# Moving the first block's gate and shift modulation columns from the matmul path to the vector-accumulated path during the input projections, with the second condition summed by accumulating DMA

A Trainium2 kernel in Tile, reviewed for correctness before it was run.

## The reference

~~~python
import jax, jax.numpy as jnp
from jax import lax
import numpy as np
D_MODEL = 1024
BATCH = 1
SEQ = 128
DEPTH = 2
DEC_BATCH = 1
DEC_SEQ = 512
PAST_LEN = 128
GRID_W = 64
N_AB = (DEPTH + 1) // 2
N_C = DEPTH // 2
MLA_HEADS = 8
QK_NOPE_DIM = 64
QK_ROPE_DIM = 32
V_HEAD_DIM = 64
Q_LORA_RANK = 384
KV_LORA_RANK = 256
ROPE_BASE = 10000.0
ROPE_AXIS_DIM = QK_ROPE_DIM // 2
Q_BLOCK = 128
ATTN_SCALE = (QK_NOPE_DIM + QK_ROPE_DIM) ** -0.5
GMLP_GROUPS = 8
GMLP_CHUNK = 128
GMLP_WIDTH = D_MODEL // 2
GMLP_GROUP_DIM = GMLP_WIDTH // GMLP_GROUPS
QA_END = Q_LORA_RANK
KVA_END = QA_END + KV_LORA_RANK
KPE_END = KVA_END + QK_ROPE_DIM
IN_AB = KPE_END + 2 * GMLP_WIDTH
MIX_AB = MLA_HEADS * V_HEAD_DIM + GMLP_WIDTH
POOL_WINDOWS = (2, 4, 8, 16)
POOL_GROUP_DIM = D_MODEL // len(POOL_WINDOWS)
D_FF = 4 * D_MODEL
N_MOD = 6
EPS = 1e-6
kernel_name = 'hybrid_mla_gmlp_pool_diffusion_step'
def rms_norm(x, g):
    x32 = x.astype(jnp.float32)
    y = x32 * lax.rsqrt(jnp.mean(x32 * x32, axis=-1, keepdims=True) + EPS)
    return (y * g.astype(jnp.float32)).astype(x.dtype)
def axial_angles(n_tokens):
    rows = n_tokens // GRID_W
    row = jnp.repeat(jnp.arange(rows), GRID_W).astype(jnp.float32)
    col = jnp.tile(jnp.arange(GRID_W), rows).astype(jnp.float32)
    inv = ROPE_BASE ** (-jnp.arange(0, ROPE_AXIS_DIM, 2, dtype=jnp.float32) / ROPE_AXIS_DIM)
    return jnp.stack([row[:, None] * inv, col[:, None] * inv], axis=1)
def apply_axial_rope(x, ang):
    B, T, H, _ = x.shape
    F = QK_ROPE_DIM // 4
    xr = x.reshape(B, T, H, 2, 2, F)
    x1, x2 = xr[..., 0, :], xr[..., 1, :]
    cos = jnp.cos(ang)[:, None].astype(x.dtype)
    sin = jnp.sin(ang)[:, None].astype(x.dtype)
    out = jnp.stack([x1 * cos - x2 * sin, x2 * cos + x1 * sin], axis=-2)
    return out.reshape(x.shape)
def mla_attention(q_nope, q_pe, k_nope, k_pe, v):
    B, T, H, _ = q_nope.shape
    nb = T // Q_BLOCK
    qn = q_nope.reshape(B, nb, Q_BLOCK, H, QK_NOPE_DIM).swapaxes(0, 1)
    qp = q_pe.reshape(B, nb, Q_BLOCK, H, QK_ROPE_DIM).swapaxes(0, 1)
    def block(args):
        qn_b, qp_b = args
        s = (jnp.einsum('bqhd,bkhd->bhqk', qn_b, k_nope)
             + jnp.einsum('bqhd,bkd->bhqk', qp_b, k_pe))
        p = jax.nn.softmax(s.astype(jnp.float32) * ATTN_SCALE, axis=-1).astype(v.dtype)
        return jnp.einsum('bhqk,bkhd->bqhd', p, v)
    o = lax.map(block, (qn, qp))
    return o.swapaxes(0, 1).reshape(B, T, H * V_HEAD_DIM)
def chunk_gmlp(u, v, v_g, w_s, b_s):
    B, T, _ = v.shape
    vn = rms_norm(v, v_g).reshape(B, T // GMLP_CHUNK, GMLP_CHUNK, GMLP_GROUPS, GMLP_GROUP_DIM)
    s = jnp.einsum('gpq,bnqgc->bnpgc', w_s, vn) + b_s.T[:, :, None]
    return u * s.reshape(B, T, GMLP_WIDTH)
def mixer_ab(h, w_in, q_a_g, kv_a_g, w_q_b, w_kv_b, v_g, w_s, b_s, w_out, ang, ctx_ckv, ctx_kpe):
    B, T, _ = h.shape
    z = h @ w_in
    q_a, kv_a, k_pe = z[..., :QA_END], z[..., QA_END:KVA_END], z[..., KVA_END:KPE_END]
    uv = jax.nn.gelu(z[..., KPE_END:])
    q = (rms_norm(q_a, q_a_g) @ w_q_b).reshape(B, T, MLA_HEADS, QK_NOPE_DIM + QK_ROPE_DIM)
    q_nope, q_pe = q[..., :QK_NOPE_DIM], q[..., QK_NOPE_DIM:]
    c_kv = rms_norm(kv_a, kv_a_g)
    if ang is None:
        keys_ckv, keys_kpe = c_kv, k_pe
    else:
        q_pe = apply_axial_rope(q_pe, ang)
        k_pe_rot = apply_axial_rope(k_pe[:, :, None, :], ang)[:, :, 0, :]
        keys_ckv = jnp.concatenate([ctx_ckv, c_kv], axis=1)
        keys_kpe = jnp.concatenate([ctx_kpe, k_pe_rot], axis=1)
    L = keys_ckv.shape[1]
    kv = (keys_ckv @ w_kv_b).reshape(B, L, MLA_HEADS, QK_NOPE_DIM + V_HEAD_DIM)
    k_nope, v = kv[..., :QK_NOPE_DIM], kv[..., QK_NOPE_DIM:]
    attn = mla_attention(q_nope, q_pe, k_nope, keys_kpe, v)
    gm = chunk_gmlp(uv[..., :GMLP_WIDTH], uv[..., GMLP_WIDTH:], v_g, w_s, b_s)
    out = jnp.concatenate([attn, gm], axis=-1) @ w_out
    return out, c_kv, k_pe
def pool_mixer(h, w_pool, scale):
    B, T, _ = h.shape
    h32 = h.astype(jnp.float32)
    cs = jnp.concatenate([jnp.zeros_like(h32[:, :1]), jnp.cumsum(h32, axis=1)], axis=1)
    t = jnp.arange(T)
    outs = []
    for gi, w in enumerate(POOL_WINDOWS):
        sl = slice(gi * POOL_GROUP_DIM, (gi + 1) * POOL_GROUP_DIM)
        start = jnp.clip(t - w // 2, 0, T)
        end = jnp.clip(t + w // 2, 0, T)
        cnt = (end - start).astype(jnp.float32)[None, :, None]
        mean = (cs[:, end, sl] - cs[:, start, sl]) / cnt
        outs.append((mean - h32[..., sl]).astype(h.dtype) @ w_pool[gi])
    return jnp.concatenate(outs, axis=-1) * scale
def squared_relu_mlp(h, w1, w2):
    a = jax.nn.relu(h @ w1)
    return (a * a) @ w2
def trunk(x, cond, ang, ctx_ckv, ctx_kpe, w_mod, b_mod, norm1_g, norm2_g, w_in_ab, q_a_g, kv_a_g,
          w_q_b, w_kv_b, gmlp_v_g, w_spatial, b_spatial, w_out_ab, w_pool, pool_scale,
          w_ff1, w_ff2, final_g):
    ckv_list, kpe_list = [], []
    for l in range(DEPTH):
        mod = (jax.nn.silu(cond) @ w_mod[l] + b_mod[l]).reshape(-1, 1, N_MOD * D_MODEL)
        sh1, sc1, g1, sh2, sc2, g2 = jnp.split(mod, N_MOD, axis=-1)
        h = rms_norm(x, norm1_g[l]) * (1 + sc1) + sh1
        if l % 2 == 0:
            i = l // 2
            c_ckv = None if ang is None else ctx_ckv[:, i]
            c_kpe = None if ang is None else ctx_kpe[:, i]
            mix, ckv, kpe = mixer_ab(h, w_in_ab[i], q_a_g[i], kv_a_g[i], w_q_b[i], w_kv_b[i],
                                     gmlp_v_g[i], w_spatial[i], b_spatial[i], w_out_ab[i],
                                     ang, c_ckv, c_kpe)
            if ang is None:
                ckv_list.append(ckv)
                kpe_list.append(kpe)
        else:
            mix = pool_mixer(h, w_pool[l // 2], pool_scale[l // 2])
        x = x + g1 * mix
        h = rms_norm(x, norm2_g[l]) * (1 + sc2) + sh2
        x = x + g2 * squared_relu_mlp(h, w_ff1[l], w_ff2[l])
    return rms_norm(x, final_g), ckv_list, kpe_list
def setup_inputs(seed: int = 0) -> dict:
    key = jax.random.key(seed)
    ks = jax.random.split(key, 26)
    f32 = jnp.float32
    def nrm(k, shape, scale):
        return jax.random.normal(k, shape, f32) * scale
    def gain(k, shape):
        return 1.0 + 0.02 * jax.random.normal(k, shape, f32)
    D = D_MODEL
    return {
        'x_prompt': nrm(ks[0], (BATCH, SEQ, D), 1.0),
        'x_sample': nrm(ks[1], (DEC_BATCH, DEC_SEQ, D), 1.0),
        'cache_ckv': nrm(ks[2], (DEC_BATCH, N_AB, PAST_LEN, KV_LORA_RANK), 1.0),
        'cache_kpe': nrm(ks[3], (DEC_BATCH, N_AB, PAST_LEN, QK_ROPE_DIM), 1.0),
        'c': nrm(ks[4], (DEC_BATCH, D), 1.0),
        'c_ctx': nrm(ks[5], (D,), 1.0),
        'w_mod': nrm(ks[6], (DEPTH, D, N_MOD * D), 0.5 * D ** -0.5),
        'b_mod': nrm(ks[7], (DEPTH, N_MOD * D), 0.02),
        'norm1_g': gain(ks[8], (DEPTH, D)),
        'norm2_g': gain(ks[9], (DEPTH, D)),
        'w_in_ab': nrm(ks[10], (N_AB, D, IN_AB), D ** -0.5),
        'q_a_g': gain(ks[11], (N_AB, Q_LORA_RANK)),
        'kv_a_g': gain(ks[12], (N_AB, KV_LORA_RANK)),
        'w_q_b': nrm(ks[13], (N_AB, Q_LORA_RANK, MLA_HEADS * (QK_NOPE_DIM + QK_ROPE_DIM)), Q_LORA_RANK ** -0.5),
        'w_kv_b': nrm(ks[14], (N_AB, KV_LORA_RANK, MLA_HEADS * (QK_NOPE_DIM + V_HEAD_DIM)), KV_LORA_RANK ** -0.5),
        'gmlp_v_g': gain(ks[15], (N_AB, GMLP_WIDTH)),
        'w_spatial': nrm(ks[16], (N_AB, GMLP_GROUPS, GMLP_CHUNK, GMLP_CHUNK), GMLP_CHUNK ** -0.5),
        'b_spatial': gain(ks[17], (N_AB, GMLP_GROUPS, GMLP_CHUNK)),
        'w_out_ab': nrm(ks[18], (N_AB, MIX_AB, D), MIX_AB ** -0.5),
        'w_pool': nrm(ks[19], (N_C, len(POOL_WINDOWS), POOL_GROUP_DIM, POOL_GROUP_DIM), POOL_GROUP_DIM ** -0.5),
        'pool_scale': gain(ks[20], (N_C, D)),
        'w_ff1': nrm(ks[21], (DEPTH, D, D_FF), D ** -0.5),
        'w_ff2': nrm(ks[22], (DEPTH, D_FF, D), D_FF ** -0.5),
        'final_g': gain(ks[23], (D,)),
    }
def reference(x_prompt, x_sample, cache_ckv, cache_kpe, c, c_ctx, w_mod, b_mod, norm1_g, norm2_g,
              w_in_ab, q_a_g, kv_a_g, w_q_b, w_kv_b, gmlp_v_g, w_spatial, b_spatial, w_out_ab,
              w_pool, pool_scale, w_ff1, w_ff2, final_g):
    y_prompt, ckv_list, kpe_list = trunk(
        x_prompt, c_ctx, None, None, None, w_mod, b_mod, norm1_g, norm2_g, w_in_ab, q_a_g, kv_a_g,
        w_q_b, w_kv_b, gmlp_v_g, w_spatial, b_spatial, w_out_ab, w_pool, pool_scale,
        w_ff1, w_ff2, final_g)
    new_ckv = jnp.stack(ckv_list, axis=1)
    new_kpe = jnp.stack(kpe_list, axis=1)
    ang = axial_angles(x_sample.shape[1])
    y_sample, _, _ = trunk(
        x_sample, c, ang, cache_ckv, cache_kpe, w_mod, b_mod, norm1_g, norm2_g, w_in_ab, q_a_g, kv_a_g,
        w_q_b, w_kv_b, gmlp_v_g, w_spatial, b_spatial, w_out_ab, w_pool, pool_scale,
        w_ff1, w_ff2, final_g)
    return (y_prompt, y_sample, new_ckv, new_kpe)
_first_inputs = setup_inputs
def setup_inputs(seed=0):
    import zlib
    import numpy as np
    out = dict(_first_inputs(seed))
    spreads = {}
    factors = {'cache_ckv': 8.0,
     'cache_kpe': 8.0,
     'norm1_g': 3.017,
     'norm2_g': 21.001,
     'q_a_g': 27.112,
     'kv_a_g': 26.987,
     'gmlp_v_g': 94.52,
     'b_spatial': 98.148,
     'pool_scale': 151.017,
     'final_g': 24.822}
    for name, (base, spread) in spreads.items():
        noise = np.random.default_rng([zlib.crc32(name.encode()), seed]).standard_normal(out[name].shape)
        drawn = base * np.exp(spread * noise) if base else spread * noise
        out[name] = __import__('jax').numpy.asarray(drawn.astype(out[name].dtype))
    for name, factor in factors.items():
        out[name] = (out[name] * factor).astype(out[name].dtype)
    return out
_narrow_inputs = setup_inputs
def setup_inputs(seed=0):
    out = dict(_narrow_inputs(seed))
    wider = {'gmlp_v_g': 3.53, 'b_spatial': 3.49, 'pool_scale': 6.18, 'final_g': 3.27}
    for name, times in wider.items():
        mean = out[name].mean()
        out[name] = (mean + times * (out[name] - mean)).astype(out[name].dtype)
    return out
_drawn_inputs = setup_inputs
def setup_inputs(seed=0):
    import zlib
    import numpy as np
    out = dict(_drawn_inputs(seed))
    spreads = {}
    factors = {}
    for name, (base, spread) in spreads.items():
        noise = np.random.default_rng([zlib.crc32(name.encode()), seed]).standard_normal(out[name].shape)
        drawn = base * np.exp(spread * noise) if base else spread * noise
        out[name] = __import__('jax').numpy.asarray(drawn.astype(out[name].dtype))
    for name, factor in factors.items():
        out[name] = (out[name] * factor).astype(out[name].dtype)
    return out
~~~

## The kernel before

This version passed the check below.

Parts that the change does not touch are left out, as marked.

~~~python
from contextlib import ExitStack
import numpy as np
import concourse.bass as bass
import concourse.tile as tile
from concourse import mybir
from concourse._compat import with_exitstack
from concourse.masks import make_identity
F32 = mybir.dt.float32
F32R = mybir.dt.float32r
AF = mybir.ActivationFunctionType
ALU = mybir.AluOpType
AX = mybir.AxisListType
PSUM = bass.MemoryType.PSUM
DRAM = bass.MemoryType.DRAM
D = 1024
KD = D // 128
NS, NP = 512, 128
T = NS + NP
NT = T // 128
NH = 8
NOPE, ROPE, VD = 64, 32, 64
RQ, RKV = 384, 256
GW = 512
FF = 4096
FB = 4
NFB = FF // (128 * FB)
PAST = 128
NKEY = PAST + T
EPS = 1e-6
EARLY = 2
EARLY_AT = 0
WO_J = 3
WO_N = 6
WO_B = 3
WO_P = (1, 3, 5, 7)
WO_D = ((0, 6), (6, 2)), ((0, 2), (2, 2), (4, 2), (6, 2))
SCALE = float((NOPE + ROPE) ** -0.5)
PAD = 8
HW = 344
RAWB = 5
POOL_AT = 6
FSTEP = (2, 0, 2, 1, 1, 1, 1, 1)
ZPOOL = 2
FIRST = True
YOUT = (
# ... lines 46 to 48 left out
FPOOL = (0,)
MID = {6: (2, 1, 0, 3)}
WIDE = (1, 2), (4, 4)
NLAST = 1
LAST_N = 6
LAST_K = (4, 5)
STEPS = (4,) * 8
TURNS = '11w', 'w', '10', 'w01', '0w1', '01110', '11W11', '1', 'w0101', 'w1', '', '1', '', '11111', '111', '', '0w'
VM_LAG = 3, 4
AHEAD = (4, 4), (1, 1, 1, 1, 1, 1, 2)
SPLIT = 3
SLOW = "ws", "wkv"
VM_AT = 11, 64
KV_LAG = 1
KV_AT = {0: 0, 2: 1, 4: 3, 6: 5, 7: 7}
UK = 192
QSTEP = 1, 1, 1, 1, 1, 1, 1, 1
ZSTEP = {'v': (2, 2, 2, 2, 2, 2, 2, 2), 'u': (2, 2, 2, 2, 2, 2, 2, 2)}
UCP = 1
MODS = (), (), ()
VLATE = 2
VPOOL = 3, 4
U_ROWS = tuple((k, 2) for k in range(0, KD, 2))
NKV = RKV + ROPE + UK
IN = RQ + RKV + ROPE + 2 * GW
def segs(c):
    out = []
    if c[0] < NS:
        out.append((c[0], min(c[1], NS), 0))
    if c[1] > NS:
        out.append((max(c[0], NS), c[1], 1))
    return out
def run_gen(g):
# ... lines 82 to 88 left out
class Background:
    def __init__(self):
        self.q = []
    def add(self, g):
        self.q.append(g)
    def step(self, n=1):
        while n > 0 and self.q:
            try:
                if next(self.q[0]) == "stop":
                    return
                n -= 1
# ... lines 100 to 104 left out
class Slots:
    def __init__(self, pools):
        self.free = [p for p, n in pools for _ in range(n)]
    def take(self, shape, dtype):
        p = self.free.pop(0)
        return p, p.tile(shape, dtype, tag="w", name="w")
class Weights:
    def __init__(self, nc, raw):
        self.nc, self.raw = nc, raw
        self.items, self.loaded, self.done = [], 0, 0
        self.raw_live, self.raw_cap, self.tiles, self.of = 0, RAWB, {}, {}
        self.raws = {}
        self.slots = None
        self.caps = {}
        self.lo = nc.vector
        self.own = {}
        self.hold = None
        self.slow = ()
        self.later, self.skip = [], False
        self.keep, self.second = {}, None
        self.lag, self.lagging = [], False
    def add(self, key, loads, size, use=None):
        self.items.append((key, loads, size, use))
    def full(self, key):
        return not self.slots.free and not (key[0] == "w1s" and self.second)
    def half(self, key):
        if self.second:
# ... lines 132 to 140 left out
    def loads(self):
        while self.loaded < len(self.items):
            key, loads, size, use = self.items[self.loaded]
            self.raw_cap = self.caps.get(key, self.raw_cap)
            if self.raw_live + len(loads) > self.raw_cap:
                return
            ts = []
            for src, shape in loads:
                t = self.raw.tile([128, 1024], F32, tag="raw", name="raw")
                n = int(np.prod(shape))
                v = t[:, 0:n]
                if len(shape) == 2:
                    v = v.rearrange("p (k n) -> p k n", k=shape[0])
                self.nc.sync.dma_start(out=v, in_=src)
                ts.append(t)
            self.raw_live += len(loads)
            self.raws[self.loaded] = ts
            self.loaded += 1
    def pump(self, n=1):
# ... lines 160 to 162 left out
        while n > 0 and self.done < len(self.items):
            self.lows()
            key, loads, size, use = self.items[self.done]
            own = self.own.get(key)
            if (use is None or key[0] == "w1s") and own is None and self.full(key) or key == self.hold:
                return
            self.loads()
            if self.done not in self.raws:
                return
            ts = self.raws.pop(self.done)
            if use is None:
                if own is None:
                    self.of[key], w = self.slots.take([128, 2, 1024], F32R)
                else:
# ... lines 177 to 179 left out
                self.nc.scalar.activation(out=hi, in_=r, func=AF.Copy)
                eng = self.nc.gpsimd if key[0] in self.slow else self.lo
                if eng is None:
                    self.nc.scalar.activation(out=lo, in_=hi.bitcast(F32), func=AF.Copy, scale=-1.0)
                    src, shape = loads[0]
                    if len(shape) == 2:
                        lo = lo.rearrange("p (k n) -> p k n", k=shape[0])
                    self.nc.gpsimd.dma_start(out=lo, in_=src, accum_op=ALU.add)
                else:
                    self.lag.append(
                        lambda: eng.tensor_tensor(out=lo, in0=r, in1=hi.bitcast(F32), op=ALU.subtract)
                    )
                self.tiles[key] = w
                rest = None
            else:
                rest = use(ts)
            self.done += 1
            for f in self.later:
                f[0] -= 1
            self.flush(0)
            if rest:
                self.skip = False
                d = self.done
                self.pump()
                rest()
                self.skip = self.done > d
            n_raw = self.keep.pop(key, len(loads))
            self.lag.append(lambda: self.used(n_raw))
            if not self.lagging:
                self.lows()
# ... lines 210 to 222 left out
    def need(self, key):
        while key not in self.tiles:
            self.skip = False
            d = self.done
            self.pump(1)
            assert self.done > d, (key, self.items[self.done][0])
            self.lows()
        if self.lag and key == self.items[self.done - 1][0]:
            self.lows()
        return self.tiles[key]
    def free(self, key):
        del self.tiles[key]
        if key in self.of:
            p = self.of.pop(key)
            if isinstance(p, tuple):
                p, users, o = p
                users[0] -= 1
                if users[0] or o == 0:
                    return
            self.slots.free.append(p)
@with_exitstack
def body(ctx, tc, a):
# ... lines 245 to 250 left out
    def pool(name, bufs, side=None, space=None):
        kw = {"reuse_waits": "tile"}
        if side:
            kw["side"] = side
        if space is not None:
            kw["space"] = space
        s = ExitStack()
        p = s.enter_context(tc.tile_pool(name=name, bufs=bufs, **kw))
        return p, s
    const, s_const = pool("const", 1)
    hp, s_hp = pool("hp", 16)
    xp, s_xp = pool("xp", 2)
    rawp, s_raw = pool("rawp", RAWB)
    sc, s_sc = pool("sc", 5)
    dr, s_dr = pool("dr", 1, space=DRAM)
    psa, s_psa = pool("psa", 1, space=PSUM)
# ... lines 267 to 271 left out
    NV = a["vecs"].shape[1]
    vecs = const.tile([128, NV], F32, name="vecs")
    cvec = const.tile([128, KD, 2], F32, name="cvec")
    nc.scalar.dma_start(out=cvec, in_=a["cvec"])
    nc.scalar.dma_start(out=vecs, in_=a["vecs"])
    ident = const.tile([128, 128], F32, name="ident")
    make_identity(nc, ident)
    ones = const.tile([128, 1], F32, name="ones")
    nc.gpsimd.memset(ones, 1.0)
    eps = const.tile([128, 1], F32, name="eps")
    nc.gpsimd.memset(eps, EPS)
    V = {}
    o = 0
# ... lines 285 to 291 left out
    sl = const.tile([128, KD, 2], F32, name="sl")
# ... lines 293 to 295 left out
    cs = const.tile([128, KD, 32], F32, name="cs")
    nc.gpsimd.memset(cs, 0.0)
    vec.tensor_tensor(out=cs[:, :, 0:2], in0=cvec, in1=sl, op=ALU.mult)
    modc = {}
    mod_ps = {}
    def mod_use(l, g, k):
        def use(ts):
            if k == 0:
                mod_ps[l, g] = psa.tile([128, 512], F32, tag="mod", name="mod_ps")
# ... lines 305 to 314 left out
            if k == KD - 1:
                row = sc.tile([128, 512], F32, tag="modrow", name="modrow", bufs=1)
                vec.tensor_copy(row, mod_ps.pop((l, g)))
                mods_due.append(lambda: mod_end(l, g, row))
        return use
    mods_due = []
    def mod_end(l, g, row):
        pt = psa.tile([128, 4, 4, 32], F32, tag="mod", name="mod_pt")
# ... lines 323 to 326 left out
        m = const.tile([128, 4, 4, 2], F32, name=f"mod{l}{g}")
# ... lines 328 to 335 left out
    def mod_done(l, j, m):
        modc[l, j] = m
        if j == 1 or j == 4:
            gain = V["n1" if j == 1 else "n2", l]
            s = const.tile([128, 8, 2], F32, name=f"s{l}{j}")
# ... lines 341 to 345 left out
        if l == 1 and j == 2:
            gp = const.tile([128, 8, 2], F32, name="gp")
# ... lines 348 to 352 left out
    sel = const.tile([128, 2], F32, name="sel")
    b1 = const.tile([128, KD], F32, name="b1")
    mod0_ps = psa.tile([128, 512], F32, tag="mod", name="mod0_ps")
    mod0_row = sc.tile([128, 512], F32, tag="modrow", name="mod0_row", bufs=1)
    dummy = const.tile([128, 1], F32, name="dummy")
    sh0 = const.tile([128, KD, 2], F32, name="sh0")
    s0 = const.tile([128, KD, 2], F32, name="s0")
# ... lines 360 to 376 left out
    def mod0_cols(f, p):
# ... lines 378 to 386 left out
        )
    def add_mod(l, g, ks=range(KD)):
        for k in ks:
            w = a["w_mod"][l, k * 128:(k + 1) * 128, :]
            st.add(
                ("mod", l, g, k),
                [(w[:, g * 2048 + h * 1024:g * 2048 + (h + 1) * 1024], (1024,)) for h in range(2)],
                0,
                mod_use(l, g, k),
            )
    one = cs.rearrange("p k n -> p (k n)")[:, 31:63]
    nc.gpsimd.memset(one[:, 0:1], 1.0)
    def vmod_use(l, j, k):
        def use(ts):
            if k == 0:
                mod_ps[l, j] = [rawp.tile([128, 1024], F32, tag="raw", name=f"acc{c}") for c in range(2)]
            acc, raw = mod_ps[l, j], ts[0]
            w = [cs[:, k, c:c + 1] for c in range(2)]
            if k == 0:
                vec.tensor_scalar(out=acc[0], in0=raw, scalar1=w[0], scalar2=None, op0=ALU.mult)
            else:
                vec.scalar_tensor_tensor(out=acc[0], in0=raw, scalar=w[0], in1=acc[0], op0=ALU.mult, op1=ALU.add)
            if k == KD - 1:
                st.later += [[VM_LAG[0], lambda: vmod_sum(l, j)], [VM_LAG[1], lambda: vmod_end(l, j)]]
            def rest():
                act(out=raw if k else acc[1], in_=raw, func=AF.Copy, scale=w[1])
                if k:
                    nc.gpsimd.tensor_tensor(out=acc[1], in0=acc[1], in1=raw, op=ALU.add)
            return rest
        return use
    def vmod_sum(l, j):
        acc = mod_ps.pop((l, j))
        ps = psa.tile([128, 512], F32, tag="mod", name="mod_ps")
        for q in range(4):
            mm(
                ps[32 * q:32 * q + 32, :], lhsT=one, rhs=acc[q % 2][:, 512 * (q // 2):512 * (q // 2) + 512],
                start=True, stop=True, tile_position=(0, 32 * q),
            )
        row = sc.tile([128, 512], F32, tag="modrow", name="modrow", bufs=1)
        vec.tensor_copy(row, ps)
        mod_ps[l, j] = row
    def vmod_end(l, j):
        row = mod_ps.pop((l, j))
        pt = psa.tile([128, 4, 4, 32], F32, tag="mod", name="vmod_pt")
        for i in range(4):
            nc.tensor.transpose(pt[:, i, :, :].rearrange("p q n -> p (q n)"), row[:, tok(i)], ident)
        m = const.tile([128, 8, 2], F32, name=f"mod{l}{j}")
        for h in range(2):
            b = V["b_mod", l][:, 8 * j + 4 * h:8 * j + 4 * h + 4]
            vec.tensor_tensor(
                out=m[:, 4 * h:4 * h + 4, :], in0=pt[:, :, 2 * h:2 * h + 2, 0],
                in1=b.unsqueeze(2).to_broadcast([128, 4, 2]), op=ALU.add,
            )
        mod_done(l, j, m)
    def vmods(l):
        for j in range(6):
            for k in range(KD):
                w = a["w_mod"][l, k * 128:(k + 1) * 128, j * 1024:(j + 1) * 1024]
                yield ("mod", l, j, k), [(w, (1024,))], 0, vmod_use(l, j, k)
            yield None
    def tok(t):
        return slice(t * 128, (t + 1) * 128)
    def rows(w, k0, nk, c0, n):
        return w[k0 * 128:(k0 + nk) * 128, c0:c0 + n].rearrange("(k p) n -> p k n", p=128)
    w_in = a["w_in"]
    kv_k = {0: 1, 1: 2, 3: 2, 5: 2, 7: 1}
    for f in range(KD):
        st.add(("mod0", f), [(a["w_m0"][f, h], (1024,)) for h in range(2)], 0, lambda ts, f=f: mod0_rows(ts, f))
        if f in KV_AT:
            k0 = KV_AT[f]
            nk = kv_k[k0]
            st.add(("kv", k0), [(rows(w_in, k0, nk, RQ, NKV), (nk, NKV))], nk * NKV)
    for k in range(0, KD, 2):
        st.add(("qa", k), [(rows(w_in, k, 2, 0, RQ), (2, RQ))], 2 * RQ)
    for k in range(0, KD, 2):
        st.add(("v", k), [(rows(w_in, k, 2, IN - GW, GW), (2, GW))], 1024)
    for k, n in U_ROWS:
        st.add(("u", k), [(rows(w_in, k, n, RQ + NKV, GW - UK), (n, GW - UK))], n * (GW - UK))
    for k in range(3):
        st.add(("wq", k), [(a["w_qx"][k * 128:(k + 1) * 128, :], (1024,))], 1024)
    st.add(("ws",), [(a["w_sp"], (1024,))], 1024)
    for k in range(2):
        st.add(("wkv", k), [(a["w_kvx"][k * 128:(k + 1) * 128, :], (1024,))], 1024)
    add_mod(0, 1)
    add_mod(0, 2)
    st.hold = ("mod", 0, 1, 0)
    wo_k = (0, 4, 1, 5, 2, 6, 7, 3)
    for k in wo_k:
        st.add(("wo", k), [(a["w_out"][k * 128:(k + 1) * 128, :], (1024,))], 1024)
    W1 = set()
    def add_w1(l, b):
        k = 0
        while k < KD:
            n = 1 if (l, b) == (0, 0) and k < 4 else 2
            W1.add(("w1", l, b, k))
            st.add(("w1", l, b, k), [(rows(a["w_ff1"][l], k, n, b * 512, 512), (n, 512))], n * 512)
            k += n
    def w1s_use(l, b, p, i):
        def use(ts):
# ... lines 486 to 492 left out
            todo = {0: (g0, f0, g0, ALU.subtract), 1: (g0, g1, g0, ALU.subtract), 2: (f0, g0, f0, ALU.add),
                    4: (g0, f1, g0, ALU.subtract)}.get(i)
            def lows():
                vec.tensor_tensor(out=w[:, 1], in0=src, in1=w[:, 0].bitcast(F32), op=ALU.subtract)
                if todo:
                    vec.tensor_tensor(out=todo[0], in0=todo[1], in1=todo[2], op=todo[3])
            st.lag.append(lows)
        return use
    fast = {}
# ... lines 502 to 516 left out
    add_w1(0, 0)
    vm = vmods(1)
    for b in range(1, NFB + 1):
        n0 = len(st.items)
        if b < NFB:
            add_w1(0, b)
        add_w2(0, b - 1)
        ws, st.items[n0:] = st.items[n0:], []
        for i, w in enumerate(ws):
            st.items.append(w)
            v = next(vm, None) if VM_AT[0] <= 8 * b + i < VM_AT[1] else None
            if v:
                st.items.append(v)
                st.caps.setdefault(v[0], RAWB - 2)
    add_w1(1, 0)
    add_w1(1, 1)
# ... lines 533 to 536 left out
    def new_x():
        hs = [xp.tile([128, 4, T], F32, tag="X", name=f"x{i}") for i in range(2)]
# ... lines 539 to 544 left out
    ssx = const.tile([128, NT], F32, name="ssx")
    wkv_t = [right0.tile([128, 2, 1024], F32R, name=f"wkv{k}") for k in range(2)]
    tq = right.tile([128, 2, T], F32, name="tq")
    junk = tq.rearrange("p a t -> p (a t)")[:, 0:1024]
    xr = right.tile([128, KD, T], F32, tag="vn", name="xr")
    xts = xr.rearrange("p k t -> p (k t)").rearrange("p (t n) -> p t n", t=NT)
    for t in range(NT):
        xt = xts[:, t, :]
        nc.sync.dma_start(out=xt, in_=a["x"][tok(t), :])
        act(out=junk, in_=xt, func=AF.Square, accum_out=ssx[:, t:t + 1])
        for q in range(2):
            pt = psp.tile([128, 4, 128], F32, tag="z", name="xt_ps")
# ... lines 557 to 560 left out
    def rsqrt_cols(ss, n, dim, nm, scale=1.0):
        y, t, v = (sc.tile([128, 8], F32, tag="m", name=nm + i, bufs=10)[:, 0:n] for i in "ytv")
# ... lines 563 to 571 left out
    def subtiles(c):
        n = c[1] - c[0]
        out = [(o, 0) for o in range(0, n - 127, 128)]
        if n % 128:
            out.append((n - 128, 128 - n % 128))
        return out
    def spread(R, y, c):
# ... lines 579 to 583 left out
    class Norm:
        n_made = 0
        def __init__(self, x, c, eng=None, first=0):
            self.x, self.c, self.n = x, c, c[1] - c[0]
            self.eng = eng or nc.gpsimd
            self.wait, self.pairs = [], None
            self.first = first
# ... lines 591 to 593 left out
            self.psum = lambda: psa.tile([128, 512], F32, tag="a", name="R_ps")
        def new(self, nm):
            return sc.tile([128, 328], F32, tag="n", name=nm)[:, 0:self.n]
        def square(self, k):
            if self.pairs is None:
                q = self.new("sq")
            else:
                if self.seen % 2 == 0:
                    self.pairs.append(new_hc("sq").bitcast(F32))
                q = self.pairs[-1][:, self.seen % 2, 0:self.n]
            act(out=q, in_=self.x[k][:, self.c[0]:self.c[1]], func=AF.Square)
            self.add()
            self.seen += 1
            if self.seen == 1:
                self.acc = q
            elif self.seen <= KD - NLAST:
                self.wait.append(q)
                if self.eng is nc.gpsimd or self.seen <= self.first:
                    self.add()
            else:
                self.last.append(q)
        def add(self):
            eng = nc.gpsimd if self.seen <= self.first else self.eng
            for q in self.wait:
                eng.tensor_tensor(out=self.acc, in0=self.acc, in1=q, op=ALU.add)
            self.wait = []
        def rest(self):
# ... lines 621 to 623 left out
            ps = self.psum()
            cols = ps[:, 400:400 + len(sub)]
            for j, (o, _) in enumerate(sub):
                for i, q in enumerate([self.acc] + self.last):
                    mm(cols[:, j:j + 1], lhsT=q[:, o:o + 128], rhs=ones, start=(i == 0), stop=(i == len(self.last)))
            y = rsqrt_cols(cols, len(sub), D, self.nm)
            self.R = ps[:, 0:self.n]
            yield "stop"
            spread(self.R, y, self.c)
            yield
    def new_hc(nm):
        return hp.tile([128, 2, HW], F32R, tag="h", name=nm)
    def new_h(nm):
        return hp.tile([128, T], F32R, tag="h", name=nm)
    def norm_h(N, s, sh, H):
# ... lines 639 to 641 left out
        for k in range(KD + 1):
            if k < KD:
                t = N.new("ht")
                ts.append(t)
                H.append(new_hc(f"h{k}"))
                for c0, c1, m in segs(c):
                    v = slice(c0 - c[0], c1 - c[0])
# ... lines 649 to 672 left out
    Rx = psa.tile([128, 512], F32, tag="a", name="Rx_ps")
    spread(Rx, rx, (0, NS))
    misc = psp.tile([128, 512], F32, tag="z", name="misc_ps")
    spread(misc[:, 0:NP], rx[:, 4:], (NS, T))
    H = [(new_h(f"hh{k}"), new_h(f"hl{k}")) for k in range(KD)]
# ... lines 678 to 699 left out
    def z_block(nm, items, n, pre=None):
        ps = [psp.tile([128, 512], F32, tag="z", name=f"{nm}_ps") for _ in range(NT)]
        for k0, nk in items:
# ... lines 703 to 713 left out
                        k == KD - 1,
                    )
                    if t == 2:
                        bg.step(ZSTEP[nm][k])
            st.free((nm, k0))
            if k0 != items[-1][0]:
                st.pump(2)
        return ps
    gkv = right.tile([128, RKV], F32, name="gkv")
    kcs = right.tile([128, 2, NS // 128, ROPE], F32, name="kcs")
    kpe = right.tile([128, 6, ROPE], F32, name="kpe")
    ps_kv = [psp.tile([128, 512], F32, tag="z", name="kv_ps") for _ in range(NT)]
    def kv_step(k):
# ... lines 727 to 757 left out
    kvt = right.tile([128, 6 * (RKV + 128) + NT * UK], F32, tag="vn", name="kvt")
# ... lines 759 to 761 left out
    xs = dr.tile([128, KD, T], F32, name="xs")
# ... lines 763 to 765 left out
    gv = right.tile([128, GW], F32, name="gv")
# ... lines 767 to 775 left out
    sskv = const.tile([128, NT], F32, name="sskv")
    def kv_post():
        nc.sync.dma_start(out=a["new_kpe"], in_=kpe[:, NT, :])
        rot = sc.tile([128, 328], F32, tag="n", name="rot")[:, 0:256].rearrange("p (a t f) -> p a t f", a=2, t=4)
# ... lines 780 to 786 left out
        for i in range(4):
            nc.gpsimd.tensor_copy(kvt[:, :, RKV + i * ROPE:RKV + (i + 1) * ROPE], kpe)
        for t in range(NT):
            junk = sc.tile([128, 328], F32, tag="n", name="junk")
            act(out=junk[:, 0:RKV], in_=kvt[:, 1 + t, 0:RKV], func=AF.Square, accum_out=sskv[:, t:t + 1])
        yield
        rkv = rsqrt_cols(sskv, NT, RKV, "rkv")
        yield
        for t in range(NT):
            v = kvt[:, 1 + t, 0:RKV]
            vec.scalar_tensor_tensor(out=v, in0=v, scalar=rkv[:, t:t + 1], in1=gkv, op0=ALU.mult, op1=ALU.mult)
        nc.gpsimd.dma_start(out=a["new_ckv"], in_=kvt[:, NT, 0:RKV])
        yield
        yield
        yield
    ckvT = [right0.tile([128, 3, NKEY], F32R, name=f"ckvT{i}") for i in range(2)]
    def ckv_post():
        for j in range(6):
            p = psa.tile([128, 3, 128], F32, tag=("a", "mod")[j % 2], name="ckvT_ps")
# ... lines 806 to 813 left out
    qaT = [right.tile([128, 3, T], F32R, name=f"qaT{i}") for i in range(2)]
    ps_qa = {(m, c): psp.tile([128, 512], F32, tag="z", name="qa_ps") for m in range(3) for c in C0}
    for k0 in range(0, KD, 2):
        w = st.need(("qa", k0))
        for k in (k0, k0 + 1):
            o = (k - k0) * RQ
            for m in range(3):
# ... lines 821 to 826 left out
                        k == KD - 1,
                    )
                if m != 1:
                    bg.step()
        st.free(("qa", k0))
        if k0 < KD - 2:
            st.pump(2)
    bg.drain()
    ug = [xp.tile([128, NT, GW], F32, tag="X", name=f"ug{i}") for i in range(2)]
    ssq = ug[0].rearrange("p t n -> p (t n)")[:, 0:T]
    qs = ug[1].rearrange("p t n -> p (t n)")[:, 0:3 * T].rearrange("p (m n) -> p m n", m=3)
    for m in range(3):
        for c in C0:
            dst, p = qs[:, m, c[0]:c[1]], ps_qa[m, c][:, 0:c[1] - c[0]]
            if c is C0[0]:
                act(out=dst, in_=p, func=AF.Copy)
            else:
                vec.tensor_copy(dst, p)
    def qa_post():
        for m in range(3):
            g = V["q_a_g"][:, m:m + 1]
            act(out=qaT[0][:, m, :], in_=qs[:, m, :], func=AF.Copy, scale=g)
            if m:
                act(out=xsq, in_=qs[:, m, :], func=AF.Square)
                nc.gpsimd.tensor_tensor(out=ssq, in0=ssq, in1=xsq, op=ALU.add)
            else:
                act(out=ssq, in_=qs[:, m, :], func=AF.Square)
            vec.scalar_tensor_tensor(
                out=qaT[1][:, m, :], in0=qs[:, m, :], scalar=g, in1=qaT[0][:, m, :].bitcast(F32),
# ... lines 856 to 859 left out
        p = psa.tile([128, 512], F32, tag="a", name="ssq_ps")
# ... lines 861 to 864 left out
        for c, j0 in (((0, NS), 0), ((NS, T), 4)):
            R = psa.tile([128, 512], F32, tag="a", name="Rq_ps")[:, 0:c[1] - c[0]]
# ... lines 867 to 870 left out
            yield "stop"
    xsq = ug[0].rearrange("p t n -> p (t n)")[:, T:2 * T]
    bg.add(qa_post())
    ps_v = z_block("v", [(k, 2) for k in range(0, KD, 2)], GW)
    bg.drain()
    ssv = const.tile([128, NT], F32, name="ssv")
    for t in range(NT):
        act(out=ug[1][:, t, :], in_=ps_v[t], func=AF.Gelu_apprx_tanh)
    act(out=ug[0][:, :, 0:UK], in_=u0, func=AF.Gelu_apprx_tanh)
    vn = right.tile([128, 2, NT, GW], F32R, tag="vn", name="vn")
    def v_post():
        for t in range(NT):
            junk = sc.tile([128, 512], F32, tag="modrow", name="junk5", bufs=1)
            act(out=junk, in_=ug[1][:, t, :], func=AF.Square, accum_out=ssv[:, t:t + 1])
            yield
        rv_ = rsqrt_cols(ssv, NT, GW, "rv")
        yield
        for t in range(NT):
            if t == VLATE:
                act(out=dummy, in_=eps, func=AF.Gelu_apprx_tanh)
                yield "late"
            v = ug[1][:, t, :]
            vec.scalar_tensor_tensor(out=v, in0=v, scalar=rv_[:, t:t + 1], in1=gv, op0=ALU.mult, op1=ALU.mult)
            hi, lo = vn[:, 0, t, :], vn[:, 1, t, :]
            act(out=hi, in_=v, func=AF.Copy)
            (nc.gpsimd if t in VPOOL else vec).tensor_tensor(out=lo, in0=v, in1=hi.bitcast(F32), op=ALU.subtract)
            yield
    vp = v_post()
    bg.add(until(vp, "late"))
    ps_u = z_block("u", U_ROWS, GW - UK)
    for t in range(NT):
        if t < UCP:
            vec.tensor_copy(ug[0][:, t, UK:GW], ps_u[t][:, 0:GW - UK])
        else:
            act(out=ug[0][:, t, UK:GW], in_=ps_u[t][:, 0:GW - UK], func=AF.Gelu_apprx_tanh)
    if UCP:
        act(out=ug[0][:, 0:UCP, UK:GW], in_=ug[0][:, 0:UCP, UK:GW], func=AF.Gelu_apprx_tanh)
    bg.drain()
    bg.add(vp)
# ... lines 910 to 914 left out
    for h in range(NH):
        q = (new_h(f"qh{h}"), new_h(f"ql{h}"))
        Q.append(q)
        for c in C0:
            n = c[1] - c[0]
            p = psp.tile([128, 512], F32, tag="z", name="q_ps")[:, 0:n]
# ... lines 921 to 929 left out
            t = sc.tile([128, 328], F32, tag="n", name="qt")[:, 0:n]
# ... lines 931 to 940 left out
    wkv = [st.need(("wkv", k)) for k in range(2)]
    st.hold = "wo", wo_k[0]
    ws = st.need(("ws",))
    for g in range(8):
        p = psp.tile([128, NT, 64], F32, tag="z", name="gm_ps")
        mm3(
            p,
            (ws[:, 0, tok(g)], ws[:, 1, tok(g)]),
            (vn[:, 0, :, g * 64:(g + 1) * 64], vn[:, 1, :, g * 64:(g + 1) * 64]),
            True,
            True,
        )
        u = ug[0][:, :, g * 64:(g + 1) * 64]
        vec.scalar_tensor_tensor(out=u, in0=p, scalar=V["b_s"][:, g:g + 1], in1=u, op0=ALU.add, op1=ALU.mult)
        if g in MODS[0]:
# ... lines 956 to 960 left out
    kT = [kvp.tile([128, NH, NKEY], F32R, name=f"kT{i}") for i in range(2)]
    vv = kvp.tile([128, 6, NH, VD], F32, name="vv")
    for i in range(2):
        ev = kT[i].rearrange("p (a b) n -> p a b n", b=2)
        nc.gpsimd.dma_start(
            out=ev[64:128, :, 0, :], in_=ckvT[i][64:128, 2, :].unsqueeze(1).to_broadcast([64, NH // 2, NKEY])
        )
        nc.gpsimd.dma_start(
            out=ev[0:64, :, 1, :], in_=ckvT[i][0:64, 2, :].unsqueeze(1).to_broadcast([64, NH // 2, NKEY])
        )
    for hp_ in range(NH // 2):
        for c0 in (0, 384):
            p = psp.tile([128, 512], F32, tag="z", name="kT_ps")[:, 0:384]
# ... lines 974 to 982 left out
            for e in range(2):
                r = slice(64 * e, 64 * e + 64)
                hi, lo = (t[r, 2 * hp_ + e, c0:c0 + 384] for t in kT)
                act(out=hi, in_=p[r, :], func=AF.Copy)
                now.append((lo, p[r, :], hi))
            late(*now)
            if hp_ * 2 + c0 // 384 in MODS[1]:
                st.pump()
    for j in range(6):
        p = psp.tile([128, 512], F32, tag="z", name="v_ps")
# ... lines 993 to 1014 left out
    PT = [at.tile([128, 4, 5, 128], F32, name="PT0"), xp.tile([128, 4, 5, 128], F32, tag="X", name="PT1")]
    PTp = rawp.tile([128, 2, 128], F32, tag="raw", name="PTp")
    O, G = {}, {}
# ... lines 1018 to 1021 left out
    def scores(i):
# ... lines 1023 to 1025 left out
        ps = ps_s.tile([128, 2, 512], F32, tag="s", name="s_ps")
# ... lines 1027 to 1045 left out
    def maxima(i):
# ... lines 1047 to 1050 left out
        m = sc.tile([128, 8], F32, tag="m", name="m", bufs=10)
# ... lines 1052 to 1058 left out
    def exps(i):
# ... lines 1060 to 1063 left out
        P = at.tile([128, 5 * 128], F32, tag="P", name="P", bufs=4)
        if kind == "s":
            act(
                out=P.rearrange("p (a b) -> p a b", a=2), in_=v, func=AF.Exp, bias=m[:, 0:1],
                accum_out=m[:, 2:3],
            )
        else:
            for e in range(2):
                act(
                    out=P[:, e * 128:(e + 1) * 128], in_=v[:, e, :], func=AF.Exp, bias=m[:, e:e + 1],
                    accum_out=m[:, 2 + e:3 + e],
                )
        cell[i] = (P, m)
    def scale(i):
# ... lines 1078 to 1084 left out
        for e in range(n):
            Pe = P[:, e * w:(e + 1) * w]
            nc.gpsimd.tensor_scalar(
                out=Pe, in0=Pe, scalar1=m[:, 4 + e:5 + e], scalar2=1.0, op0=ALU.mult, op1=ALU.mult
            )
# ... lines 1090 to 1094 left out
    def t_bank():
        if st.items[st.done][0][0] == "mod":
            return ps_t.tile([128, 512], F32, tag="t", name="t_ps")
        n_t[0] += 1
        if n_t[0] % 3:
            return ps_t.tile([128, 512], F32, tag="t", name="t_ps")
        return psa.tile([128, 512], F32, tag="mod", name="t_ps")
    def transposes(i):
        kind, h, t = steps[i]
        todo = []
        if kind == "s":
            P = cell.pop(i)[0]
            part = PT[h % 2].rearrange("p t j n -> p (t j n)")
            for j in range(5):
# ... lines 1109 to 1112 left out
                if b % 4 == 3:
                    v = slice((b - 3) * 128, (b + 1) * 128)
                    todo.append((part[:, v], cell["pt"]))
            return todo
        pt = t_bank()
        if kind == "p":
            P = cell.pop(i)[0]
# ... lines 1120 to 1156 left out
    def values(i, now):
        kind, h, t = steps[i]
        if kind == "s" and h % 2 and t == 3:
            ps = psa.tile([128, 512], F32, tag="a", name="o_ps")
# ... lines 1161 to 1168 left out
        elif kind == "g":
            ps = psa.tile([128, 512], F32, tag="mod" if h == NH // 2 - 1 else "a", name="op_ps")
# ... lines 1171 to 1178 left out
    WO_AT = n_st + EARLY_AT
# ... lines 1180 to 1221 left out
    for k in range(4):
        st.own["w1", 0, 0, k] = lambda: fa.tile([128, 2, 512], F32R, tag="aa", name="w1h")
# ... lines 1224 to 1237 left out
    def bank(nm, n):
        return psm.tile([128, 512], F32, tag="m", name=nm)[:, 0:n]
    OG = [O[k] if k < 4 else G[k - 4] for k in range(8)]
    H = [[], []]
    for ci, c in enumerate(C0):
        n = c[1] - c[0]
        N = Norm(x, c)
# ... lines 1245 to 1269 left out
    def mlp(l, C, H, lead, CL, per_d, per_c, mid, tick=None, turn=None, seven=False):
        A = {}
# ... lines 1272 to 1288 left out
        def square_relu(b, f, pss):
            if (b, f) not in A:
                A[b, f] = fa.tile([128, 2, T], F32R, tag="aa", name="aa")
            aa = A[b, f]
            r = fr.tile([128, 2, 344], F32, tag="r", name="r").rearrange("p a n -> p (a n)")
# ... lines 1294 to 1320 left out
        B = {}
        def sums(k, where):
            n = C[0][1]
            q, s = (fr.tile([128, 2, HW], F32, tag="r", name=f"ts{i}")[:, :, 0:n] for i in range(2))
# ... lines 1325 to 1361 left out
        def up7(b, p):
# ... lines 1363 to 1380 left out
            for j in (f, g):
                A[b, j] = fa.tile([128, 2, T], F32R, tag="aa", name="aa")
                rs[j] = fr.tile([128, 2, HW], F32, tag="r", name="r").rearrange("p a n -> p (a n)")
            def new(nm):
                return sc.tile([128, 328], F32, tag="n", name=nm)[:, 0:n]
# ... lines 1386 to 1467 left out
        def room(k):
# ... lines 1469 to 1473 left out
            if k == 2:
                cell["room"] = [fa.tile([128, 2, T], F32R, tag="aa", name="room") for _ in range(3)]
# ... lines 1476 to 1573 left out
    cnt = const.tile([128, 4, 4, 8], F32, name="cnt")
    nc.gpsimd.dma_start(out=cnt, in_=a["cnt"])
    norms = {}
    G_ORDER, POOL_ORDER = (3, 2, 1, 0), (2, 1, 0, 3)
    HALO = 16
# ... lines 1579 to 1586 left out
    def pool_h(ci):
        N = norms[C0[ci]]
# ... lines 1589 to 1602 left out
    def keep():
        n = C0[0][1]
        row = sc.tile([128, 512], F32, tag="modrow", name="halo", bufs=1)
# ... lines 1606 to 1608 left out
    def next_h():
        for g in G_ORDER:
            hg[1, g] = fa.tile([128, 2, 344], F32, tag="aa", name=f"hh{g}")
# ... lines 1612 to 1614 left out
    def windows(ci, g, eng):
        c = C1[ci]
        W = 2 << g
        j0 = pcol(ci, c[0]) - W // 2
        L = pcol(ci, c[1] - 1) + W // 2 - j0
# ... lines 1620 to 1624 left out
        while w < W:
# ... lines 1626 to 1628 left out
            else:
                nxt = fr.tile([128, 2, 344], F32, tag="r", name="win")[:, :, 0:L]
# ... lines 1631 to 1634 left out
    def pool_diff(ci, g):
        c = C1[ci]
        W = 2 << g
        src = cell.pop(("win", g)) if g else None
        p0 = pcol(ci, c[0])
        L = pcol(ci, c[1] - 1) + 1 - p0
# ... lines 1641 to 1682 left out
    def final_tile(t, fg):
        y = rawp.tile([128, D], F32, tag="raw", name="y")
        ss = sc.tile([128, 8], F32, tag="m", name="ssy", bufs=10)
# ... lines 1686 to 1706 left out
    LT = (T // 128 - 2, T // 128 - 1)
    LB = ((0, 4), (4, 6), (6, 8))
    def last_tiles(d):
        if d == 0:
            cell["y"] = [rawp.tile([128, D], F32, tag="raw", name="y") for _ in LT]
            cell["yp"] = {}
            cell["ssl"] = sc.tile([128, 8], F32, tag="m", name="ssl", bufs=10)
        todo = {3: (0, 1), 4: (2, 3), 6: (4, 5), 7: (6, 7)}.get(d, ())
        ss = cell["ssl"].rearrange("p (t n) -> p t n", t=2)
        for k in todo:
            if k % 4 == 0:
                cell["yp"][k // 4] = [psa.tile([128, 512], F32, tag=g, name="y_ps") for g in ("a", "mod")]
            for i, t in enumerate(LT):
                nc.tensor.transpose(cell["yp"][k // 4][i][:, tok(k % 4)], x[k][:, tok(t)], ident)
            for n, (k0, k1) in enumerate(LB):
                if k != k1 - 1:
                    continue
                for i in range(2):
# ... lines 1725 to 1727 left out
                    if n < ZPOOL:
                        junk = fr.tile([128, 2, 344], F32, tag="r", name="junk6").rearrange("p a n -> p (a n)")
# ... lines 1730 to 1736 left out
    def last_out():
        ss = cell["ssl"].rearrange("p (t n) -> p t n", t=2)
        sums = sc.tile([128, 8], F32, tag="m", name="sums", bufs=10)[:, 0:2]
# ... lines 1740 to 1763 left out
    def final(c):
        if c[0] == 0:
            fg = rawp.tile([128, D], F32, tag="raw", name="fg")
# ... lines 1767 to 1773 left out
    def pool_mm(ci, N, gs=POOL_ORDER):
        c = C1[ci]
        p0 = pcol(ci, c[0])
        L = pcol(ci, c[1] - 1) + 1 - p0
# ... lines 1778 to 1789 left out
    N = {}
# ... lines 1791 to 1830 left out
    H = H1
# ... lines 1832 to 1880 left out
def kernel(**inputs):
# ... lines 1882 to 1923 left out
    for n in arrays:
        arrays[n] = np.ascontiguousarray(arrays[n])
        a[n] = nc.dram_tensor(n, arrays[n].shape, mybir.dt.from_np(arrays[n].dtype), kind="ExternalInput").ap()
    for n, shape in outs.items():
        a[n] = nc.dram_tensor(n, shape, F32, kind="ExternalOutput").ap()
# ... lines 1929 to 1939 left out
~~~

## The change

Sixteen of the layer-0 modulation weight rows, for the attention gate and the MLP shift, are now streamed between the qa, v and u projection weights, so that attention has only eight modulation items left to pump. They reuse the layer-1 scheme: the Vector engine accumulates one condition and ScalarE scales rows for the other. That second sum moves from a GpSimd add to an accumulating DMA. Keys and tile names become distinct, consecutive vm items are kept in order, and the v-norm scratch leaves the `modrow` slot.

~~~diff
--- before.py
+++ after.py
@@ -58,8 +58,9 @@
 AHEAD = (4, 4), (1, 1, 1, 1, 1, 1, 2)
 SPLIT = 3
 SLOW = "ws", "wkv"
 VM_AT = 11, 64
+VM_Z = {("qa", 0): 2, ("qa", 2): 2, ("qa", 4): 2, ("qa", 6): 2, ("v", 6): 2, ("u", 0): 2, ("u", 2): 2, ("u", 4): 2}
 KV_LAG = 1
 KV_AT = {0: 0, 2: 1, 4: 3, 6: 5, 7: 7}
 UK = 192
 QSTEP = 1, 1, 1, 1, 1, 1, 1, 1
@@ -199,9 +200,10 @@
             self.flush(0)
             if rest:
                 self.skip = False
                 d = self.done
-                self.pump()
+                if self.done < len(self.items) and self.items[self.done][3] is None:
+                    self.pump()
                 rest()
                 self.skip = self.done > d
             n_raw = self.keep.pop(key, len(loads))
             self.lag.append(lambda: self.used(n_raw))
@@ -410,9 +412,9 @@
                 st.later += [[VM_LAG[0], lambda: vmod_sum(l, j)], [VM_LAG[1], lambda: vmod_end(l, j)]]
             def rest():
                 act(out=raw if k else acc[1], in_=raw, func=AF.Copy, scale=w[1])
                 if k:
-                    nc.gpsimd.tensor_tensor(out=acc[1], in0=acc[1], in1=raw, op=ALU.add)
+                    nc.gpsimd.dma_start(out=acc[1], in_=raw, accum_op=ALU.add)
             return rest
         return use
     def vmod_sum(l, j):
         acc = mod_ps.pop((l, j))
@@ -429,21 +431,21 @@
         row = mod_ps.pop((l, j))
         pt = psa.tile([128, 4, 4, 32], F32, tag="mod", name="vmod_pt")
         for i in range(4):
             nc.tensor.transpose(pt[:, i, :, :].rearrange("p q n -> p (q n)"), row[:, tok(i)], ident)
-        m = const.tile([128, 8, 2], F32, name=f"mod{l}{j}")
+        m = const.tile([128, 8, 2], F32, name=f"vm{l}{j}")
         for h in range(2):
             b = V["b_mod", l][:, 8 * j + 4 * h:8 * j + 4 * h + 4]
             vec.tensor_tensor(
                 out=m[:, 4 * h:4 * h + 4, :], in0=pt[:, :, 2 * h:2 * h + 2, 0],
                 in1=b.unsqueeze(2).to_broadcast([128, 4, 2]), op=ALU.add,
             )
         mod_done(l, j, m)
-    def vmods(l):
-        for j in range(6):
+    def vmods(l, js=range(6)):
+        for j in js:
             for k in range(KD):
                 w = a["w_mod"][l, k * 128:(k + 1) * 128, j * 1024:(j + 1) * 1024]
-                yield ("mod", l, j, k), [(w, (1024,))], 0, vmod_use(l, j, k)
+                yield ("vm", l, j, k), [(w, (1024,))], 0, vmod_use(l, j, k)
             yield None
     def tok(t):
         return slice(t * 128, (t + 1) * 128)
     def rows(w, k0, nk, c0, n):
@@ -455,22 +457,30 @@
         if f in KV_AT:
             k0 = KV_AT[f]
             nk = kv_k[k0]
             st.add(("kv", k0), [(rows(w_in, k0, nk, RQ, NKV), (nk, NKV))], nk * NKV)
+    vm = vmods(0, (2, 3))
+    def add_vm(key):
+        for _ in range(VM_Z.get(key, 0)):
+            v = next(vm) or next(vm)
+            st.items.append(v)
+            st.caps.setdefault(v[0], RAWB - 2)
     for k in range(0, KD, 2):
         st.add(("qa", k), [(rows(w_in, k, 2, 0, RQ), (2, RQ))], 2 * RQ)
+        add_vm(("qa", k))
     for k in range(0, KD, 2):
         st.add(("v", k), [(rows(w_in, k, 2, IN - GW, GW), (2, GW))], 1024)
+        add_vm(("v", k))
     for k, n in U_ROWS:
         st.add(("u", k), [(rows(w_in, k, n, RQ + NKV, GW - UK), (n, GW - UK))], n * (GW - UK))
+        add_vm(("u", k))
     for k in range(3):
         st.add(("wq", k), [(a["w_qx"][k * 128:(k + 1) * 128, :], (1024,))], 1024)
     st.add(("ws",), [(a["w_sp"], (1024,))], 1024)
     for k in range(2):
         st.add(("wkv", k), [(a["w_kvx"][k * 128:(k + 1) * 128, :], (1024,))], 1024)
-    add_mod(0, 1)
     add_mod(0, 2)
-    st.hold = ("mod", 0, 1, 0)
+    st.hold = ("mod", 0, 2, 0)
     wo_k = (0, 4, 1, 5, 2, 6, 7, 3)
     for k in wo_k:
         st.add(("wo", k), [(a["w_out"][k * 128:(k + 1) * 128, :], (1024,))], 1024)
     W1 = set()
@@ -716,9 +726,9 @@
                     if t == 2:
                         bg.step(ZSTEP[nm][k])
             st.free((nm, k0))
             if k0 != items[-1][0]:
-                st.pump(2)
+                st.pump(4)
         return ps
     gkv = right.tile([128, RKV], F32, name="gkv")
     kcs = right.tile([128, 2, NS // 128, ROPE], F32, name="kcs")
     kpe = right.tile([128, 6, ROPE], F32, name="kpe")
@@ -829,9 +839,9 @@
                 if m != 1:
                     bg.step()
         st.free(("qa", k0))
         if k0 < KD - 2:
-            st.pump(2)
+            st.pump(4)
     bg.drain()
     ug = [xp.tile([128, NT, GW], F32, tag="X", name=f"ug{i}") for i in range(2)]
     ssq = ug[0].rearrange("p t n -> p (t n)")[:, 0:T]
     qs = ug[1].rearrange("p t n -> p (t n)")[:, 0:3 * T].rearrange("p (m n) -> p m n", m=3)
@@ -879,10 +889,9 @@
     act(out=ug[0][:, :, 0:UK], in_=u0, func=AF.Gelu_apprx_tanh)
     vn = right.tile([128, 2, NT, GW], F32R, tag="vn", name="vn")
     def v_post():
         for t in range(NT):
-            junk = sc.tile([128, 512], F32, tag="modrow", name="junk5", bufs=1)
-            act(out=junk, in_=ug[1][:, t, :], func=AF.Square, accum_out=ssv[:, t:t + 1])
+            act(out=vn[:, 0, t, :], in_=ug[1][:, t, :], func=AF.Square, accum_out=ssv[:, t:t + 1])
             yield
         rv_ = rsqrt_cols(ssv, NT, GW, "rv")
         yield
         for t in range(NT):
~~~

## The check

The check is the build for the chip, then a run in the instruction-level simulator with its race detector on. The run must end, and the outputs must be finite and agree with the reference within bounds. The ways it can end:

A. it passes
B. a data race: two accesses to the same memory (SBUF, PSUM or DRAM) that nothing orders, a PSUM bank conflict among them
C. a semaphore race: a wait that different increments can meet, or an increment or clear that is not ordered with a wait and can change what the wait sees
D. deadlock or hang: instructions wait on each other for ever, whether the build finds the cycle, the simulator stops, or the run times out
E. NaN or inf turns up in an output or on the way
F. wrong values: finite, but they differ from the reference by more than the check allows
G. a read of memory that was never written or still holds another tile's data, or an access out of bounds
H. the build refuses the kernel: no space, an operand or instruction that the hardware rules do not allow, or a check of the builder such as low-precision accumulation
I. the chip stops the program with an error

## The review, before the run

**Item count and coverage.** `VM_Z` sums to 8 over qa, 2 after `("v", 6)` and 6 after u, which is 16, and `vmods(0, (2, 3))` yields 16 items. The `None` after j=2 is skipped by `next(vm) or next(vm)` on the ninth call. Group 1 of `add_mod` covered columns 2048 to 4095, which are exactly j=2 and j=3. Rebinding `vm = vmods(1)` comes after the last `add_vm` call.

**Order inside one accumulation.** vm items now come in adjacent pairs. An unconditional nested `self.pump()` would emit k1's add before k0's `act(out=acc[1])`. The new test `self.items[self.done][3] is None` blocks that. After k1 the nested item is a weight, and `rest()` follows it.

**Lags.** For j=2, k=7 the sum counter starts at 3. It falls to 2 on the item itself, 1 on the nested v0 and 0 on v2. The end runs at v4, and j=3 first allocates its accumulators after v6. For j=3 the sum runs at wq0 and the end at wq1, both ahead of the hold at `("mod", 0, 2, 0)`. `modc[0, 2]` and `modc[0, 3]` therefore exist well before the output projection.

**Raw slots.** There are five. The two accumulators sit beside at most three raws, because `caps` sets `RAWB - 2` when the first vm item is considered for loading. Accumulators of j=2 and j=3 do not overlap. The cap is sticky, so it stays at 3 until something sets it again. That is stricter than before: a mod item needs 2 raws, so it still loads when nothing else is live. `need` also advances, because `lows()` returns used raws before the load.

**Accumulating DMA.** `nc.gpsimd.dma_start(out=acc[1], in_=raw, accum_op=ALU.add)` reads `raw` after ScalarE's in-place scale and modifies `acc[1]`. Tile must order each one after the previous one, and the matmuls in `vmod_sum` after the last. The Trainium skill's DMA page says accumulates on the same bytes need the earlier semaphore. Here that is an ordinary write-after-write on one tile. The kernel already accumulates by DMA into `lo` after a ScalarE write, so the form is known to build. SBUF as source and back-to-back accumulation are new. The dtype is fp32 on both sides, 128 by 1024. This place deserves the least trust.

**`modrow` and PSUM `mod`.** `row` lives from `vmod_sum` to `vmod_end` in one slot. The old `junk5` shared that tag and could have been written in between, and it now goes to `vn[:, 0, t, :]`. The PSUM `mod` tile is copied out at once. `ckv_post` also uses that tag, but its evacuation does not depend on the vm sums. `t_bank` tests for `"mod"`, and the remaining `add_mod(0, 2)` items keep that key. vm items hold no bank across items.

**`vn` as scratch.** Its first write is now the Square. The slot's former owner `kvt` has its last visible reader, the gelu of `u0`, emitted earlier. The Copy into `hi` overwrites every square before the spatial matmuls read it. `accum_out` is fp32; even if the sum used f32r-rounded squares, the effect over 512 terms would be tiny.

**Names and keys.** `mod_ps[0, 2]` is shared by vm j=2 and matmul group 2, but it is popped at v4, long before the held group starts. `vm02` does not collide with `mod02`. The item keys are distinct too, so the hold cannot catch a vm item.

**Layout.** `m[:, 4h+i, c]` comes from `pt[:, i, 2h+c, 0]`, as in layer 1, and bias columns `8*j+4*h` are the same scheme. Columns 1 and 2 of `one` hold condition values, but only column 0 is read back. Const space is unchanged: one 32-float tile became two of 16.

**Not visible.** Other caps and the pump points in attention are left out. Fewer mod items there should only make those pumps return at the `wo` hold.

A 77%, B 5%, C 1%, D 5%, E 1%, F 4%, G 2%, H 4%, I 1%.

Forecast: A

## The result

The version passed the check. It also gave the right result on a Trainium2 chip.

## An earlier try

An earlier version of this change deadlocked:

~~~text
DeadlockException: Deadlock detected!
Tile raw_2723 (needed by I-2724, InstDMACopy from kernel.py::155) is waiting for a slot of tag 'raw' (without tag= or offset=, a tile's tag is its name) of pool 'rawp' (bufs=5); all of that tag's slots are held by PTp_1807, raw_2043, raw_2045, raw_2072, raw_2074.
Tile mod02_2105 (needed by I-2106, InstTensorTensor from kernel.py::331) is waiting for a slot of tag 'mod02' (without tag= or offset=, a tile's tag is its name) of pool 'const' (bufs=1); all of that tag's slots are held by mod02_963.
Tile t_ps_2113 (needed by I-2117, InstMatmult from kernel.py::1136) is waiting for a slot of tag 'mod' of pool 'psa' (bufs=1); all of that tag's slots are held by mod_pt_2100.
If the tiles on a line above must be live at the same time, raise bufs= for their tag or give some of them another tag.
  line 1937, in kernel: with tile.TileContext(nc) as tc:
~~~

From that version to this one:

~~~diff
--- before.py
+++ after.py
@@ -195,19 +195,20 @@
             else:
                 rest = use(ts)
             self.done += 1
             for f in self.later:
                 f[0] -= 1
             self.flush(0)
             if rest:
                 self.skip = False
                 d = self.done
-                self.pump()
+                if self.done < len(self.items) and self.items[self.done][3] is None:
+                    self.pump()
                 rest()
                 self.skip = self.done > d
             n_raw = self.keep.pop(key, len(loads))
             self.lag.append(lambda: self.used(n_raw))
             if not self.lagging:
                 self.lows()
             n -= 1
     def lows(self):
         todo, self.lag = self.lag, []
@@ -425,19 +426,19 @@
             )
         row = sc.tile([128, 512], F32, tag="modrow", name="modrow", bufs=1)
         vec.tensor_copy(row, ps)
         mod_ps[l, j] = row
     def vmod_end(l, j):
         row = mod_ps.pop((l, j))
         pt = psa.tile([128, 4, 4, 32], F32, tag="mod", name="vmod_pt")
         for i in range(4):
             nc.tensor.transpose(pt[:, i, :, :].rearrange("p q n -> p (q n)"), row[:, tok(i)], ident)
-        m = const.tile([128, 8, 2], F32, name=f"mod{l}{j}")
+        m = const.tile([128, 8, 2], F32, name=f"vm{l}{j}")
         for h in range(2):
             b = V["b_mod", l][:, 8 * j + 4 * h:8 * j + 4 * h + 4]
             vec.tensor_tensor(
                 out=m[:, 4 * h:4 * h + 4, :], in0=pt[:, :, 2 * h:2 * h + 2, 0],
                 in1=b.unsqueeze(2).to_broadcast([128, 4, 2]), op=ALU.add,
             )
         mod_done(l, j, m)
     def vmods(l, js=range(6)):
         for j in js:
~~~

## Which parts matter

Each of these was run through the same check:

- the change without its part at lines 203 to 414 (from `self.pump()`) of the kernel before: read memory that it had not written, or went out of bounds ("RuntimeError: Attempt to read data for sbuf tensor acc1_581 (id: 80) accessed memory that's potentially conflicting with /   - raw_340 (line 150, id: 63) /   - raw_410 (line 150, id: 68)")
- the change without its part at lines 833 to 884 (from `st.pump(2)`) of the kernel before: passed the check

## Why

**Order inside a pair of vm items.** `VM_Z` places these items two at a time, so the item after an even k is another vm item. The code emits the first write of `acc[1]` in the k=0 item's `rest()`, through `act(out=raw if k else acc[1], in_=raw, func=AF.Copy, scale=w[1])`. With an unconditional `self.pump()` before `rest()`, the k=1 item would run nested inside k=0 and add into `acc[1]` before anything had written it. The k=0 copy would then overwrite that sum.

The guard `self.items[self.done][3] is None` lets only a plain weight run nested, so k=0 writes before k=1 adds.

The run without lines 203 to 414 fits this. It read `acc1_581` over memory "potentially conflicting with" `raw_340` and `raw_410`, which is a read of a slot before its new tile was written. That run dropped the guard and the accumulating DMA together. The trace above needs only the missing guard, but the guard alone was not run.

**Names in the `const` pool.** In the earlier try `vmod_end` named its tile `mod{l}{j}` and `mod_end` named its own `mod{l}{g}`. With l=0, j=2 and g=2 both are `mod02`, with one slot. Only these two calls make that name in the code shown.

The holder, `mod02_963`, comes first in code order: it is the gate tile of `vmod_end(0, 2)`. The waiter, `mod02_2105`, comes later, from `add_mod(0, 2)` after the hold. The gate's readers belong to the output projection, after attention.

The waiter's write, I-2106, needs the holder's slot. `t_ps_2113` in turn waits for the `mod` bank held by `mod_pt_2100`, made just before the waiter. I-2106 is presumably what drains that bank, though its line is left out. Attention cannot advance, so the gate's readers never run. The name `vm{l}{j}` gives each tile its own slot. The step from that try to this version also added the guard, so the two were not separated, but the message names the tag.

**Counts.** Eight entries of 2 give 16 items, exactly j=2 and j=3 of eight rows, the columns that `add_mod(0, 1)` had covered. The order is `u4`, vm, vm, `u6`, `wq0`, `wq1`. By the lags 3 and 4, the j=3 sum falls at `wq0` and its end at `wq1`, before the hold `("mod", 0, 2, 0)`. `mod_ps[0, 2]` is popped at the v4 item, before matmul group 2 uses the same key.

**Raw slots.** The cap of `RAWB - 2` = 3 raws plus two accumulators fills the five slots and no more. Without that cap, raws and accumulators would compete for five slots (not run).

**Accumulating DMA.** Each `dma_start(out=acc[1], in_=raw, accum_op=ALU.add)` must follow the scale of `raw` and the previous write of `acc[1]` (the k=0 copy or an earlier add), and `vmod_sum` must follow the last. All go through tiles, so Tile's tracking orders them. The race detector passed this version.

**Parts that did not matter for passing.** Without lines 833 to 884, which restores the qa `st.pump(2)` and the `junk5` scratch, the check passed.

Not settled: whether the GpSimd add with the guard kept would also pass, and which of the two fixes the earlier deadlock needed beyond what its message names.

## On a chip

The version also gave the right result on a Trainium2 chip, so the simulator's pass carried over for the inputs that were run. The least certain point was the chain of accumulating DMAs into one SBUF tile. The Trainium skill's page "DMA: Bandwidth & Descriptors" says nothing holds the destination between an accumulate's read and its write, so each one needs the earlier DMA's semaphore; the code leaves that wait to Tile.

## The review in hindsight

The forecast A was right. Two of its steps are backed by the other runs. One was the paragraph on order inside one accumulation, which saw that an unconditional nested pump "would emit k1's add before k0's `act(out=acc[1])`". The other was the line "`vm02` does not collide with `mod02`". The run with the first part removed and the earlier deadlock match these two points.

The place named as deserving the least trust, the accumulating DMA, proved sound. The guard and the tile name carried more of the risk; the review gave the guard a short paragraph and the name one sentence.

One remark is weaker than it reads: "The old `junk5` shared that tag and could have been written in between". The run that kept `junk5`, with the qa pump back at 2, passed. The review's own counts put the j=2 row's life inside the v weights, before `v_post` is created, and the j=3 row's life between `wq0` and `wq1`. Whether those items are ever pumped while the squares run depends on pump depth, which the review did not count, and a wait for the slot would not by itself be a deadlock.

## What to carry to other kernels

When items of a work queue can run nested inside each other, check what happens when two of the same accumulation stand side by side: the first write of the accumulator must be emitted before any add into it. When a second producer starts making tiles in a pool with one buffer, compare the generated names, because where no tag is given an equal name shares the slot; if the first tile's readers come after the second tile's write, the build can end in a deadlock. For chained accumulating DMAs on the same bytes, find what makes each wait for the one before.
